# A change to a kernel

A Trainium2 kernel in raw Bass. Each change is traced through the code before it is run; then its result is given, and at the end why.

## The inputs

From the reference program:

~~~python
D_MODEL = 2048
BATCH = 1
SEQ = 512
DEPTH = 1
GRID_W = 64
HEAD_DIM = 128
MIX_WIDTH = D_MODEL
NA_WIDTH = MIX_WIDTH // 2
DA_WIDTH = MIX_WIDTH - NA_WIDTH
NA_HEADS = NA_WIDTH // HEAD_DIM
DA_HEADS = DA_WIDTH // HEAD_DIM
DA_QK_DIM = HEAD_DIM // 2
NA_WIN_ROWS_MAX = 8
NA_WIN_COLS = 16
T5_BUCKETS = 32
T5_MAX_DIST = 128
D_FF = -(-8 * D_MODEL // (3 * 256)) * 256
Q_BLOCK = 128
EPS = 1e-6
PROJ_WIDTH = 3 * NA_WIDTH + 2 * DA_HEADS * 2 * DA_QK_DIM + DA_WIDTH
kernel_name = "hybrid_na_diffattn_adaln_block"
_drawn_inputs = setup_inputs
def setup_inputs(seed: int = 0) -> dict:
    key = jax.random.key(seed)
    ks = jax.random.split(key, 20)
    f32 = jnp.float32
    D = D_MODEL
    nrm = lambda k, shape, s: jax.random.normal(k, shape, f32) * s
    return {
        "x": nrm(ks[0], (BATCH, SEQ, D), 1.0),
        "c": nrm(ks[1], (BATCH, D), 1.0),
        "w_ada": nrm(ks[2], (DEPTH, D, 6 * D), 0.5 * D ** -0.5),
        "b_ada": nrm(ks[3], (DEPTH, 6 * D), 0.01),
        "norm1_g": 1.0 + nrm(ks[4], (DEPTH, D), 0.02),
        "w_in": nrm(ks[5], (DEPTH, D, PROJ_WIDTH), D ** -0.5),
        "na_rpb": nrm(ks[6], (DEPTH, NA_HEADS, 2 * NA_WIN_ROWS_MAX - 1, 2 * NA_WIN_COLS - 1), 0.5),
        "na_out_g": 1.0 + nrm(ks[7], (DEPTH, NA_WIDTH), 0.02),
        "da_lambda": nrm(ks[8], (DEPTH, 4, DA_QK_DIM), 0.1),
        "da_subln_g": 1.0 + nrm(ks[9], (DEPTH, HEAD_DIM), 0.02),
        "t5_table": nrm(ks[10], (T5_BUCKETS, DA_HEADS), 0.5),
        "w_out": nrm(ks[11], (DEPTH, MIX_WIDTH, D), MIX_WIDTH ** -0.5),
        "norm2_g": 1.0 + nrm(ks[12], (DEPTH, D), 0.02),
        "w_gate": nrm(ks[13], (DEPTH, D, D_FF), D ** -0.5),
        "w_up": nrm(ks[14], (DEPTH, D, D_FF), D ** -0.5),
        "w_down": nrm(ks[15], (DEPTH, D_FF, D), D_FF ** -0.5),
        "final_g": 1.0 + nrm(ks[16], (D,), 0.02),
    }
def setup_inputs(seed=0):
    import zlib
    import numpy as np
    out = dict(_drawn_inputs(seed))
    spreads = {}
    factors = {'b_ada': 3.978,
     'norm1_g': 8.0,
     'na_out_g': 8.0,
     'da_lambda': 5.745,
     'da_subln_g': 8.0,
     't5_table': 2.825,
     'norm2_g': 8.0,
     'final_g': 2.906}
    for name, (base, spread) in spreads.items():
        noise = np.random.default_rng([zlib.crc32(name.encode()), seed]).standard_normal(out[name].shape)
        drawn = base * np.exp(spread * noise) if base else spread * noise
        out[name] = __import__('jax').numpy.asarray(drawn.astype(out[name].dtype))
    for name, factor in factors.items():
        out[name] = (out[name] * factor).astype(out[name].dtype)
    return out
~~~

## The kernel

This version passes the check below. Parts that the changes do not touch are left out, as marked.

~~~python
import math
from contextlib import ExitStack
import numpy as np
import concourse.bass as bass
from concourse import mybir
from concourse.alu_op_type import AluOpType as ALU
F32 = mybir.dt.float32
F32R = mybir.dt.float32r
ACT = mybir.ActivationFunctionType
AX = mybir.AxisListType
P = 128
D = 2048
S = 512
KT = D // P
QB = S // P
NH = 16
NAH = 8
GW = 64
WIN = 16
RR, RC = 15, 31
GR = S // GW
TC = GW // QB
SUB = 8
SW = SUB * GR
NSUB = GW // SUB
# ... lines 26 to 28 left out
FF = 5632
FT = FF // P
CH = 4
FC = FT // CH
HALF = KT // 2
PW = HALF * P
DK = (6, 5)
HS = S // 2
NPL = 4
FS = FT - NPL
NF = 7
# ... lines 40 to 45 left out
BW = 2 * (NAH - 1) * GW
RAW_A, RAW_B = 6, 4
FIRST = 2
KA, KB = 8, 5
# ... lines 50 to 55 left out
ADA_O = 72
MIX_POOL = 12
MLP0 = WO0 + 2 * KT
STR0 = MLP0 + 4 * NPL
# ... lines 60 to 65 stand in the diff
    b = np.where(n < 8, n, np.minimum(large, 15))
    return [int(np.argmax(b == t)) for t in range(16)] + [S]
def layer(nc, x, c, w_ada, b_ada, norm1_g, w_first, w_in, rpb, na_g, lam_p, sub_g, t5, w_out, norm2_g, w_gu, w_down,
          final_g, out):
    ctx = ExitStack()
    with ctx:
        def sb(name, cols, dt=F32, parts=P):
            return ctx.enter_context(nc.sbuf_tensor(name, [parts, cols], dt))
        def sem(name):
            return ctx.enter_context(nc.semaphore(name))
        def bank(name):
            return ctx.enter_context(nc.psum_tensor(name, [P, S], F32))
        h_at = (nc.sbuf_base + 31) // 32 * 32
        H_hi = sb("H_hi", KT * S, F32R)
        H_lo = sb("H_lo", KT * S, F32R)
        x_at = (nc.sbuf_base + 31) // 32 * 32
        X = sb("X", KT * S)
        W_hi = sb("W_hi", 2 * PW, F32R)
        W_lo = sb("W_lo", 2 * PW, F32R)
        raw_at = (nc.sbuf_base + 31) // 32 * 32
        raw = sb("raw", RAW_A * PW)
        W2_hi = nc.alloc_sbuf_tensor_at("W2_hi", [P, PW], F32R, offset=raw_at + RAW_B * PW * 4)
        W2_lo = nc.alloc_sbuf_tensor_at("W2_lo", [P, PW], F32R, offset=raw_at + (RAW_B + 1) * PW * 4)
        sq_at = (nc.sbuf_base + 31) // 32 * 32
# ... lines 90 to 108 left out
        sb("line_pad", (-((nc.sbuf_base + 31) // 32 * 32) % LINE) // 4 or 16)
        overlay = (nc.sbuf_base + 31) // 32 * 32
        assert overlay % LINE == 0 and x_at % LINE == 0
        att = sb("att", 8192)
        q_lo, k_lo = sb("q_lo", S, F32R), sb("k_lo", S, F32R)
        adar = sb("adar", 2 * 1024)
        csb = sb("csb", D)
        TW = HALF * HS
        def form_pair(name, hi_at, lo_at):
# ... lines 118 to 131 stand in the diff
        PT = [[split_att[:, S * (2 * i + w):S * (2 * i + w + 1)] for w in range(2)] for i in range(2)]
        q_hi, k_hi, V_hi = [split_att[:, S * i:S * (i + 1)] for i in (4, 5, 6)]
        vT = att[:, 13 * S:14 * S]
        V_low = nc.alloc_sbuf_tensor_at("V_low", [P, S], F32R, offset=x_at + (KT - 1) * S * 4)
# ... lines 136 to 140 left out
        first = [att[:, 1024 * s:1024 * s + 1024] for s in range(8)]
        mod_rows = [att[:, 2048 * s:2048 * s + 2048] for s in range(4)]
        sq1 = [sq[:, 0:S], sq[:, S:2 * S], gate, ftile]
        key_stage = [adar[:, S * s:S * s + S] for s in range(4)]
        key_land = raw[:, RAW_B * PW:RAW_B * PW + S]
        rpb_d = nc.dram_tensor("rpb_d", [2 * PAD + NAH * RR * RC], F32, kind="Internal")
# ... lines 147 to 154 stand in the diff
        key_banks = (Pb[1], Pb[0], Sb[0], Sb[1], Tb[0], Tb[1], Ob, Mb)
        c_banks = (Sb[0], Sb[1], Tb[0], Tb[1])
        raw_in = [sem(f"raw_in{i}") for i in range(RAW_A)]
        hi_done, lo_done = sem("hi_done"), sem("lo_done")
        used = sem("used")
# ... lines 160 to 192 left out
        na_scaled = sem("na_scaled")
        mix_hi, mix_ready, mix_ready_p = sem("mix_hi"), sem("mix_ready"), sem("mix_ready_p")
        x_new = sem("x_new")
        t_made, h2_hi = sem("t_made"), sem("h2_hi")
# ... lines 197 to 204 stand in the diff
        y_made, y_out = sem("y_made"), sem("y_out")
        def blocks(ap):
            return ap.rearrange("p (q t) -> p q t", t=P)
        def w_parts(slot):
            if slot < 2:
                return W_hi[:, slot * PW:slot * PW + PW], W_lo[:, slot * PW:slot * PW + PW]
            return W2_hi[:, :], W2_lo[:, :]
        def form_parts(slot):
            if slot < 2:
                hi, lo = w_parts(slot)
                return hi.rearrange("p (k c) -> p k c", c=HS), lo.rearrange("p (k c) -> p k c", c=HS)
            c0 = (slot - 3) * 4 * S
            return [h[:, c0:c0 + 4 * S].rearrange("p (k c) -> p k c", c=S)[:, :, HS:S] for h in (H_hi, H_lo)]
        def raw_part(slot):
# ... lines 219 to 232 stand in the diff
            return (hi, lo, full), k
        def f_home(t):
            triple, k = f_place(t)
# ... lines 236 to 247 left out
        def down_cols(q, by_row):
            return DK[down_piece(q, by_row)[0] % 2] * P
        def landings(slot, group):
            return 16 * group + 16 * (3, 3, 4, 4, 1 - NK, 1 - NK)[slot]
# ... lines 252 to 254 left out
        LATE_SLOTS = (2, 3, 0, 1)
# ... lines 256 to 265 left out
        def wait_before(eng, passed, what, value):
            eng.wait_ge(what, value)
# ... lines 268 to 296 left out
        def _(sp):
            def load(slot, src, cols):
                sp.dma_start(raw[:, slot * PW:slot * PW + cols], src).then_inc(raw_in[slot], 16)
            def load_head(p, w, each):
                piece = w + 2 * (each == 4 and w >= 2)
                if isinstance(p, int) and p < FIRST:
                    half, c0 = piece % 2, (3 * p + piece // 2) * P
# ... lines 304 to 355 left out
            def load_na_bias(a):
                for r in range(GR):
                    src = bass.AP(rpb_d, PAD + r * RC - SUB, [[RR * RC, NAH], [1, TC], [RC, GR], [1, 4 * SUB]])
# ... lines 359 to 399 left out
            for w in range(RAW_B):
                sp.wait_ge(lo_done, 6 * (NH - 1) + w + 1)
                load(w, w_out[PAIR_SRC[w]], PW)
            for j in range(4):
                sp.wait_ge(lo_done, WO0 + j + 1)
# ... lines 405 to 412 left out
            with sp.Fori(1, KT // 2 - 1) as i:
                for v in range(AO):
                    if v < 4:
                        sp.wait_ge(lo_done, 4 * i + (WO0 + v + 1))
# ... lines 417 to 419 left out
            for j in range(4):
                sp.wait_ge(lo_done, MLP0 - 4 + j + 1)
                load(j, w_gu[PAIR_SRC[j]], PW)
            with sp.Fori(1, NPL) as f:
                for j in range(4):
                    sp.wait_ge(lo_done, 4 * f + (MLP0 + j - 3))
                    load(j, w_gu[bass.ds(4 * f + j, 1)].rearrange("a p n -> (a p) n"), PW)
            def load_form(f, slot):
                load(slot, w_gu[bass.ds(4 * f + slot, 1)].rearrange("a p n -> (a p) n"), PW)
            for slot, j in ((0, 0), (2, 2), (3, 3), (1, 1)):
# ... lines 430 to 442 stand in the diff
                row = 2 * i + ((2 * c + p // 2) * KT + b)
# ... lines 444 to 454 stand in the diff
                sp.wait_ge(lo_done, down_no(0, 0, q - 3))
                load_down(0, 0, q)
            def load_pair(c, i, by_row=False):
                for q in range(8):
                    sp.wait_ge(lo_done, down_no(c, i, q - 3))
                    load_down(c, i, q, by_row)
# ... lines 461 to 470 left out
        def _(pe):
            def tile(bank, w, j, src_hi, src_lo, k, start, stop):
                wh, wl = w[0][:, j * P:j * P + P], w[1][:, j * P:j * P + P]
                xh, xl = src_hi[:, k * S:k * S + S], src_lo[:, k * S:k * S + S]
# ... lines 475 to 477 left out
            def piece(n, slot, bank, src_hi, src_lo, kts, last_k, between=()):
                pe.wait_ge(lo_done, n + 1)
                for j, k in enumerate(kts):
                    if j in between:
                        between[j]()
                    mm = tile(bank, w_parts(slot), j, src_hi, src_lo, k, k == 0, k == last_k)
                mm.then_inc(used, 1)
            def pair(n, banks, ready, between1=(), between2=()):
                for order, slots, n1, between in ((PAIR1, (0, 2), n, between1), (PAIR2, (1, 2), n + 2, between2)):
                    seen = set()
                    for i, (b, k) in enumerate(order):
                        if i in between:
                            between[i]()
                        if b not in seen:
                            pe.wait_ge(lo_done, n1 + b + 1)
# ... lines 493 to 495 left out
                        mm = tile(banks[b], w_parts(slots[b]), k % HALF, H_hi, H_lo, k, k == 0, k == KT - 1)
                        if k % HALF == HALF - 1:
                            mm.then_inc(used, 1)
            def half_kts(h):
                return range(HALF * h, HALF * h + HALF)
            def scores(a, kind, q):
# ... lines 502 to 507 left out
                for m in range(maps):
# ... lines 509 to 512 left out
                    cols = slice(q * P, q * P + P)
# ... lines 514 to 537 left out
            def weigh_na(a, g):
# ... lines 539 to 543 left out
                def part(v, out, c0, first=False, last=False):
# ... lines 545 to 651 left out
            pe.matmul(Mb[:, :], ones[:, :], rstd[:, :], start=False, stop=True).then_inc(sq_summed, 1)
# ... lines 653 to 655 left out
            for k in range(KT):
                pe.wait_ge(lo_done, k + 1)
                pe.wait_ge(h_ready, k + 1)
                for b in range(KA):
                    mm = tile(key_banks[b], w_parts(k % 2), b, H_hi, H_lo, k, k == 0, k == KT - 1)
                mm.then_inc(used, 1)
# ... lines 662 to 666 left out
            for h in range(2):
                head_piece(0, h, 4, {j: lambda k=k: pe.wait_ge(h_shifted, k + 1) for j, k in enumerate(half_kts(h))})
# ... lines 669 to 681 left out
            last = NH - 1
# ... lines 683 to 693 left out
            with pe.Fori(1, KT // 2) as i:
                for b in range(2):
                    m = 2 * i + b
                    pe.wait_ge(x_new, m - 1)
                    for h in range(2):
                        piece(2 * m + (WO0 + h), h, Tb[b], H_hi, H_lo, half_kts(h), KT - 1)
            col_sum(1)
            pair(MLP0, Pb, lambda k: pe.wait_ge(mlp_ready, k + 1))
            with pe.Fori(1, NPL) as f:
                for g in range(2):
                    pe.wait_ge(f_made if g else gated, f)
# ... lines 705 to 742 stand in the diff
            def down_pair(c, i, banks, banks_free, f_wait=False, by_row=False):
                for q in range(8):
                    p, b = down_piece(q, by_row)
                    if p == 0:
                        banks_free(b)
                    t0 = FD * c + (0, DK[0], FC, FC + DK[0])[p]
                    n = down_no(c, i, q)
                    pe.wait_ge(lo_done, n + 1)
                    wh, wl = w_parts(q % 2)
                    for j in range(DK[p % 2]):
                        t = t0 + j
                        if f_wait and b == 0:
                            pe.wait_ge(f_ready, t + 1)
                        hi, lo = wh[:, j * P:j * P + P], wl[:, j * P:j * P + P]
                        xh, xl, _ = f_home(t)
                        pe.matmul(banks[b][:, :], hi, xh, start=(p == 0 and j == 0), stop=False)
                        pe.matmul(banks[b][:, :], hi, xl, start=False, stop=False)
                        mm = pe.matmul(banks[b][:, :], lo, xh, start=False, stop=(p == 3 and j == DK[1] - 1))
# ... lines 761 to 768 stand in the diff
            with pe.Fori(1, HALF // 2) as j:
                two_pairs(0, j)
            two_pairs(1, 0, f_wait=True)
            with pe.Fori(1, HALF // 2 - 1) as j:
# ... lines 773 to 776 left out
        def _(act):
            def split(n, slot, raw_slot, count, cols=PW, slot_free=2):
                act.wait_ge(raw_in[raw_slot], count)
                if slot_free:
                    act.wait_ge(used, n + (1 - slot_free))
                act.activation(w_parts(slot)[0][:, 0:cols], raw[:, raw_slot * PW:raw_slot * PW + cols],
                               ACT.Copy).then_inc(hi_done, 1)
# ... lines 784 to 793 left out
            def take_out(p, w, each, views, what, scale):
                act.wait_ge(used, piece_no(p, w, each) + 1)
                act.activation(*views, ACT.Copy, scale=scale).then_inc(what, 1)
            def take_q(p, each, kind):
                take_out(p, 1, each, q_views(kind, q_hi, Pb[0][:, :]), q_high, -q_scale(kind))
            def take_v4(p, kind):
                if kind == "na":
                    last = NSUB - 1
                    dst, src = key_subs(vT, False), key_subs(Pb[1][:, :], True)
                    act.wait_ge(used, piece_no(p, 3, 4) + 1)
                    act.activation(dst[:, 0], src[:, last], ACT.Copy).then_inc(v_part, 1)
# ... lines 805 to 807 left out
            def take_turned_na(a, g):
# ... lines 809 to 811 left out
                act.activation(PN_hi[:, g * S:g * S + S], Tb[g][:, :], ACT.Copy).then_inc(t_high, 2)
            def take_turned(a, k):
# ... lines 814 to 816 left out
                act.activation(PT[k % 2][0], Tb[k % 2][:, :], ACT.Copy).then_inc(t_high, 1)
            def take_v_high(a):
                act.wait_ge(v_turned, a + 1)
                act.activation(V_hi, Mb[:, :], ACT.Copy).then_inc(v_high, 1)
# ... lines 821 to 1001 left out
            last = NH - 1
            def split_out(i, j, slot=None, slot_free=2):
                if j == 4:
                    i, j = i + 1, 0
                split(4 * i + (WO0 + j), j % 2 if slot is None else slot, j, landings(j, i + NH),
                      slot_free=slot_free)
# ... lines 1008 to 1040 left out
                    split_out(KT // 2, 3, 2)
            def split_gu(f, j, slot_free=2):
                split(MLP0 + 4 * f + j, j % 2, j, landings(j, f + GRP0), slot_free=slot_free)
            def t_high_half(u):
# ... lines 1045 to 1057 stand in the diff
            for f in range(1, NPL):
                for j in range(1, 4):
                    split_gu(f, j)
                    if 3 * f - 4 + j < HALF:
                        t_high_half(3 * f - 4 + j)
                act.wait_ge(used, MLP0 + 4 * f + 2)
                act.wait_ge(f_made, f)
                act.activation(gate, Pb[0][:, :], ACT.Silu).then_inc(gated, 1)
# ... lines 1066 to 1097 stand in the diff
                    f_landed(act, t)
                    hi, _, full = f_home(t)
                    act.activation(hi, full, ACT.Copy).then_inc(f_hi, 1)
            def split_down(c, i, q, by_row=False, slot_free=2):
                if isinstance(q, int) and q == 8:
# ... lines 1103 to 1114 stand in the diff
                split_down(0, 0, q)
                f_high(*ts)
            for q in range(1, 9):
                split_down(0, 1, q)
                if q <= 28 - FD:
                    f_high(FD + q - 1)
            def down_pair(c, i, by_row=False, end=9):
                for q in range(1, end):
                    split_down(c, i, q, by_row)
# ... lines 1124 to 1135 left out
        def _(dve):
            def split(n, slot, raw_slot, cols=PW):
                dve.wait_ge(hi_done, n + 1)
                hi, lo = w_parts(slot)
                dve.tensor_tensor(lo[:, 0:cols], raw[:, raw_slot * PW:raw_slot * PW + cols], hi[:, 0:cols].bitcast(F32),
                                  ALU.subtract).then_inc(lo_done, 1)
            def split_head(p, w, each):
                split(piece_no(p, w, each), w % 2, w)
            def dot(wt, acc, count_sem):
                half = acc % 2
# ... lines 1146 to 1504 left out
            def out_pair(i):
# ... lines 1506 to 1539 left out
                dve.tensor_copy(modp[:, bass.ds(AO * i + (64 + ADA_O - AO), AO)], st[:, 0:AO]).then_inc(kept, 1)
# ... lines 1541 to 1571 left out
            def split_gu(f, j):
                split(MLP0 + 4 * f + j, j % 2, j)
            def make_t(u):
                s0 = 6 * u
                half = slice(u * HS, u * HS + HS)
                for i, (dst, k) in enumerate(((Ea, u), (Eb, u + HALF))):
                    at = slice(k * S, k * S + S)
# ... lines 1579 to 1600 stand in the diff
            dve.wait_ge(gated, 1)
            dve.wait_ge(used, MLP0 + 4)
            dve.tensor_tensor(ftile, gate, Pb[1][:, :], ALU.mult).then_inc(f_made, 1)
            for f in range(1, NPL):
                for j in range(1, 4):
                    split_gu(f, j)
                    u = 3 * f - 4 + j
                    if u < HALF:
# ... lines 1609 to 1658 stand in the diff
                    dve.wait_ge(f_hi, t + 1)
                    hi, lo, full = f_home(t)
                    dve.tensor_tensor(lo, full, hi.bitcast(F32), ALU.subtract).then_inc(f_ready, 1)
            def split_down(c, i, q, by_row=False):
                if q == 8:
                    c, i, q = (c, i + 1, 0) if not isinstance(i, int) or i < HALF - 1 else (c + 1, 0, 0)
# ... lines 1665 to 1675 stand in the diff
                          (8, ())):
# ... lines 1677 to 1683 stand in the diff
                    f_low(FD + q - 1)
            for b in range(2):
                add_down(0, 1, b, Tb)
            def down_pair(c, i, banks, by_row=False):
                for q in range(1, 9):
                    if not (by_row and q == 8):
                        split_down(c, i, q, by_row)
                    if by_row and q == 6:
                        add_down(c, i, 0, banks, by_row)
                for b in range(1 if by_row else 0, 2):
                    add_down(c, i, b, banks, by_row)
# ... lines 1695 to 1712 left out
            for k in range(KT):
                xk = X[:, k * S:k * S + S]
                dve.scalar_tensor_tensor(xk, xk, gfin[:, k:k + 1], Mb[:, :], ALU.mult, ALU.mult).then_inc(y_made, 1)
        @block.gpsimd
        def _(pool):
# ... lines 1718 to 1732 left out
            for t in range(16):
                lo, hi = starts[t], starts[t + 1]
# ... lines 1735 to 1767 left out
            def da_bias(a):
                src = bass.AP(t5_d, 0, [[1024, NAH], [1, P], [1, BW]])
                pool.dma_start(bias, src[bass.ds(a - NAH, 1)].rearrange("a p u -> (a p) u")).then_inc(bias_in, 16)
            def add_square(k, n):
# ... lines 1772 to 1774 left out
                pool.tensor_tensor(sqacc[:, :], sqacc[:, :], sq[:, S:2 * S], ALU.add).then_inc(sq_added, 1)
# ... lines 1776 to 1795 left out
            for k in range(MIX_POOL):
                pool.wait_ge(mix_hi, k + 1)
                pool.tensor_tensor(H_lo[:, k * S:k * S + S], X[:, k * S:k * S + S], H_hi[:, k * S:k * S + S].bitcast(F32),
                                   ALU.subtract).then_inc(mix_ready_p, 1)
# ... lines 1800 to 1807 left out
            def store_f(f):
                pool.wait_ge(f_made, f + 1)
                pool.dma_start(f_d.ap()[bass.ds(f, 1)].rearrange("a p n -> (a p) n"), ftile).then_inc(f_stored, 16)
            def load_f(r, n_used):
                t0, t1 = F_RUNS[r]
                pool.wait_ge(used, n_used)
                pool.wait_ge(f_stored, 16 * t1)
                triple, k = f_place(t0)
                land = triple[2][:, k * S:(k + t1 - t0) * S].rearrange("p (t n) -> p t n", n=S)
# ... lines 1817 to 1823 stand in the diff
            pool.memset(sqacc[:, :], 0.0).then_inc(acc_zero, 1)
            for r, q in ((7, 2), (8, 2), (9, 4), (10, 4), (11, 6), (12, 6)):
                load_f(r, down_no(0, HALF - 1, q))
            pool.wait_ge(acc_zero, 3)
            with pool.Fori(0, KT - 1) as m:
# ... lines 1829 to 1870 left out
~~~

## The check

Each version is built for the chip and then run in the instruction-level simulator with its race detector on. The run must end, and the outputs must be finite and agree with the reference within bounds. A version can fail by a data race, a semaphore race, a deadlock, NaN or inf, wrong values, a read of memory that it has not written, or a refusal by the build. The simulator fills memory that was never written with NaN and refuses most reads of bytes that still belong to an earlier tile.

## Change 1, to the kernel above

~~~diff
--- before.py
+++ after.py
@@ -60,6 +60,9 @@
 DOWN0 = STR0 + NF * FS
 GRP0 = NH + KT // 2
 PAD = 64
+SPLIT_NO = {"A11": 0, "A22": 2, "S3": 3, "S2": 4, "S1": 5, "A12": 6, "S4": 8}
+FORM_SLOT = {"A11": 0, "A22": 1, "S2": 0, "S3": 3, "S1": 4, "A12": 1, "S4": 3}
+FORM_RAW = {"A11": 0, "A22": 3, "S2": 3, "S3": 0, "S1": 2, "A12": 1, "S4": 1}
 def bucket_starts():
     n = np.arange(S)
     large = 8 + np.floor(2 * np.log2(np.maximum(n, 1) / 8) + 1e-9).astype(int)
@@ -118,14 +121,22 @@
             hi = nc.alloc_sbuf_tensor_at(name + "_hi", [P, TW], F32R, offset=hi_at)
             lo = nc.alloc_sbuf_tensor_at(name + "_lo", [P, TW], F32R, offset=lo_at)
             return hi, lo, nc.alloc_sbuf_tensor_at(name + "_f", [P, TW], F32, offset=lo_at)
+        def both_parts(name, at, cols):
+            both = nc.alloc_sbuf_tensor_at(name, [P, 2 * cols], F32R, offset=at)
+            return both[:, :].rearrange("p (w c) -> p w c", w=2)
         T1, T2, T3 = [form_pair(f"T{i + 1}", overlay + 8 * i * TW, overlay + 8 * i * TW + 4 * TW) for i in range(3)]
         T4 = form_pair("T4", raw_at + RAW_B * PW * 4, sq_at)
+        assert sq_at == raw_at + RAW_B * PW * 4 + 4 * TW
+        T1w, T2w, T3w = [both_parts(f"T{i + 1}w", overlay + 8 * i * TW, TW) for i in range(3)]
+        T4w = both_parts("T4w", raw_at + RAW_B * PW * 4, TW)
+        Hw = both_parts("Hw", h_at, KT * S)
         tail = nc.alloc_sbuf_tensor_at("tail", [P, 4 * HS], F32, offset=overlay + 24 * TW)
         Ea, Eb = tail[:, 0:S], tail[:, S:2 * S]
-        p1s, u2, u3, u4 = [tail[:, HS * i:HS * i + HS] for i in range(4)]
+        p1s, u2, u3 = tail[:, 0:S], tail[:, 0:HS], tail[:, S:S + HS]
         H_f = nc.alloc_sbuf_tensor_at("H_f", [P, KT * S], F32, offset=h_at + KT * S * 4)
         gf = sb("gf", 2 * S)
         gate, ftile = gf[:, 0:S], gf[:, S:2 * S]
+        gate_a, gate_b = gate[:, 0:HS], gate[:, HS:S]
         E0 = [att[:, S * q:S * q + S] for q in range(4)]
         E1 = [att[:, S * (4 + q):S * (5 + q)] for q in range(2)]
         split_att = nc.alloc_sbuf_tensor_at("split_att", [P, 7 * S], F32R, offset=overlay + 6 * S * 4)
@@ -147,8 +158,9 @@
         t5_d = nc.dram_tensor("t5_d", [NAH, 1024], F32, kind="Internal")
         f_d = nc.dram_tensor("f_d", [FT, P, S], F32, kind="Internal")
         keys_d = nc.dram_tensor("keys_d", [NK, P, S], F32, kind="Internal")
-        Pb = [bank("P0"), bank("P1")]
-        Sb = [bank("S0"), bank("S1")]
+        PS = ctx.enter_context(nc.psum_tensor("PS", [P, 2 * S], F32))
+        Pb = [bank("P0"), PS[:, 0:S]]
+        Sb = [PS[:, S:2 * S], bank("S1")]
         Tb = [bank("T0"), bank("T1")]
         Ob = bank("O")
         Mb = bank("M")
@@ -197,8 +209,8 @@
         mlp_ready = sem("mlp_ready")
         gated, f_made, f_hi = sem("gated"), sem("f_made"), sem("f_hi")
         t_step, t_hi, t_lo = sem("t_step"), sem("t_hi"), sem("t_lo")
-        summed, p1_kept, u_made = sem("summed"), sem("p1_kept"), sem("u_made")
-        c12_made, gate_a, gate_b = sem("c12_made"), sem("gate_a"), sem("gate_b")
+        summed, p1_kept, b_kept, u_made = sem("summed"), sem("p1_kept"), sem("b_kept"), sem("u_made")
+        c11_made, c12_made, c2_made, silu_made = sem("c11_made"), sem("c12_made"), sem("c2_made"), sem("silu_made")
         f_stored, f_ready = sem("f_stored"), sem("f_ready")
         f_in = [sem(f"f_in{i}") for i in range(7)]
         dve_passed, pool_passed = sem("dve_passed"), sem("pool_passed")
@@ -219,14 +231,16 @@
             return raw[:, slot * PW:slot * PW + PW]
         def raw_form(slot):
             return raw_part(slot).rearrange("p (k c) -> p k c", c=HS)
-        FORM_SLOT = (0, 1, 3, 4, 0, 1, 3)
-        FORM_RAW = (0, 3, 0, 2, 3, 1, 1)
+        def nth(f):
+            return f - (NPL - 1)
+        def split_no(f, a):
+            return STR0 + 1 if isinstance(f, int) and f == NPL and a == "A11" else NF * f + (STR0 - NF * NPL + SPLIT_NO[a])
         def form_no(f, i):
             return NF * f + (STR0 - NF * NPL + i)
         def f_place(t):
             t = t if t < 28 else t - 28
             if t < 8 or 12 <= t < 16:
-                (hi, lo, full), k = (T3, T1, None, T2)[t // 4], t % 4
+                (hi, lo, full), k = (T2, T3, None, T1)[t // 4], t % 4
             else:
                 hi, lo, full = H_hi, H_lo, H_f
                 k = {2: t - 4, 4: t - 8, 5: t - 8, 6: t - 24}[t // 4]
@@ -430,13 +444,13 @@
                 sp.wait_ge(lo_done, STR0 - 4 + j + 1)
                 load_form(NPL, slot)
             with sp.Fori(NPL + 1, FT) as f:
-                sp.wait_ge(summed, 4 * f + (3 - 4 * (NPL + 1)))
+                sp.wait_ge(lo_done, split_no(f, "S3") - NF)
                 load_form(f, 0)
-                sp.wait_ge(lo_done, form_no(f, 4 - NF))
+                sp.wait_ge(lo_done, split_no(f, "S1") - NF)
                 load_form(f, 2)
                 sp.wait_ge(summed, 4 * f + (4 - 4 * (NPL + 1)))
                 load_form(f, 3)
-                sp.wait_ge(lo_done, form_no(f, 0))
+                sp.wait_ge(lo_done, split_no(f, "S4") - NF)
                 load_form(f, 1)
             def load_down(c, i, q, by_row=False):
                 p, b = down_piece(q, by_row)
@@ -444,11 +458,12 @@
                 k0 = DK[0] * P * (p % 2)
                 cols = down_cols(q, by_row)
                 load(q % 4, w_down[bass.ds(row, 1)].rearrange("a p n -> (a p) n")[:, k0:k0 + cols], cols)
-            sp.wait_ge(summed, 4 * FS - 1)
+            sp.wait_ge(lo_done, split_no(FT - 1, "S3"))
             load_down(0, 0, 0)
-            sp.wait_ge(lo_done, DOWN0)
+            sp.wait_ge(lo_done, split_no(FT - 1, "S1"))
+            load_down(0, 0, 2)
+            sp.wait_ge(lo_done, split_no(FT - 1, "S4"))
             load_down(0, 0, 1)
-            load_down(0, 0, 2)
             sp.wait_ge(summed, 4 * FS)
             load_down(0, 0, 3)
             for q in range(4, 8):
@@ -705,38 +720,41 @@
                     for h in range(2):
                         piece(4 * f + (MLP0 + 2 * g + h), h, Pb[g], H_hi, H_lo, half_kts(h), KT - 1)
             def column(src, k0, c0, step):
-                return [[a[:, (k0 + j) * step + c0:(k0 + j) * step + c0 + HS] for a in src[0:2]] for j in range(HALF)]
-            H = (H_hi, H_lo)
-            B11, B21, B22 = column(H, 0, 0, S), column(H, HALF, 0, S), column(H, HALF, HS, S)
-            T1c, T2c, T3c, T4c = [column(t, 0, 0, HS) for t in (T1, T2, T3, T4)]
-            def form(f, i, bank, rhs, start=True, reopen=False):
-                pe.wait_ge(lo_done, form_no(f, i + 1))
-                wh, wl = form_parts(FORM_SLOT[i])
-                out = bank[:, 0:HS]
+                return [src[:, :, (k0 + j) * step + c0:(k0 + j) * step + c0 + HS] for j in range(HALF)]
+            B11, B21, B22 = column(Hw, 0, 0, S), column(Hw, HALF, 0, S), column(Hw, HALF, HS, S)
+            T1c, T2c, T3c, T4c = [column(t, 0, 0, HS) for t in (T1w, T2w, T3w, T4w)]
+            def form(f, a, bank, rhs, start=True, reopen=False):
+                pe.wait_ge(lo_done, split_no(f, a))
+                wh, wl = form_parts(FORM_SLOT[a])
+                out = bank[:, 0:S].rearrange("p (w c) -> p w c", w=2)
                 for j in range(HALF):
                     hi, lo = [w[:, j // 2, (j % 2) * P:(j % 2) * P + P] for w in (wh, wl)]
-                    xh, xl = rhs[j]
-                    pe.matmul(out, hi, xh, start=start and j == 0, stop=False, skip_group_check=reopen)
-                    pe.matmul(out, hi, xl, start=False, stop=False, skip_group_check=reopen)
-                    mm = pe.matmul(out, lo, xh, start=False, stop=j == HALF - 1, skip_group_check=reopen)
+                    pe.matmul(out, hi, rhs[j], start=start and j == 0, stop=False, skip_group_check=reopen)
+                    mm = pe.matmul(out[:, 0, :], lo, rhs[j][:, 0, :], start=False, stop=j == HALF - 1,
+                                   skip_group_check=reopen)
                 mm.then_inc(used, 1)
             def product_set(f, first=False):
-                pe.wait_ge(gated, NPL) if first else pe.wait_ge(gate_a, f - NPL)
-                form(f, 0, Pb[0], B11, reopen=True)
+                pe.wait_ge(gated, NPL) if first else pe.wait_ge(c11_made, nth(f) - 1)
+                form(f, "A11", Pb[0], B11, reopen=True)
                 if first:
                     pe.wait_ge(f_made, NPL)
                     pe.wait_ge(t_lo, 4 * HALF)
                 else:
-                    pe.wait_ge(u_made, 5 * f - 5 * NPL)
-                form(f, 1, Pb[1], T4c)
-                form(f, 2, Sb[0], T3c)
-                form(f, 3, Sb[1], T1c)
-                form(f, 4, Tb[0], T2c)
-                pe.wait_ge(p1_kept, f - (NPL - 1))
-                form(f, 5, Pb[0], B21, start=False, reopen=True)
+                    pe.wait_ge(c2_made, 2 * f - 2 * NPL)
+                form(f, "A22", Pb[1], T4c)
                 if not first:
-                    pe.wait_ge(c12_made, f - NPL)
-                form(f, 6, Tb[1], B22)
+                    pe.wait_ge(u_made, 4 * f - (4 * NPL + 3))
+                form(f, "S2", Tb[0], T2c)
+                if not first:
+                    pe.wait_ge(u_made, 4 * f - 4 * NPL)
+                form(f, "S3", Sb[1], T3c)
+                if not first:
+                    pe.wait_ge(c12_made, 2 * f - 2 * NPL)
+                form(f, "S1", Sb[0], T1c, reopen=True)
+                pe.wait_ge(p1_kept, nth(f))
+                form(f, "A12", Pb[0], B21, start=False, reopen=True)
+                pe.wait_ge(c2_made, 2 * f - (2 * NPL - 2))
+                form(f, "S4", Sb[0], B22, start=False, reopen=True)
             product_set(NPL, True)
             with pe.Fori(NPL + 1, FT) as f:
                 product_set(f)
@@ -761,8 +779,8 @@
                     mm.then_inc(used, 1)
             def added(c, i):
                 return lambda b: pe.wait_ge(x_new, 2 * i + (KT * (c + 1) - 3 + b))
-            down_pair(0, 0, Sb, lambda b: pe.wait_ge(u_made, 5 * FS), f_wait=True)
-            down_pair(0, 1, Tb, lambda b: pe.wait_ge(c12_made, FS))
+            down_pair(0, 0, (Ob, Mb), lambda b: pe.wait_ge(u_made, 4 * FS - 3), f_wait=True)
+            down_pair(0, 1, Tb, lambda b: pe.wait_ge(u_made, 4 * FS - 3))
             def two_pairs(c, j, f_wait=False, by_row=False):
                 down_pair(c, 2 * j, Sb, added(c, 2 * j), f_wait)
                 down_pair(c, 2 * j + 1, Tb, added(c, 2 * j + 1), by_row=by_row)
@@ -1045,13 +1063,13 @@
                 for i, t in enumerate((T1, T3, T2, T4)):
                     act.wait_ge(t_step, 6 * u + 3 + i)
                     act.activation(t[0][:, u * HS:u * HS + HS], t[2][:, u * HS:u * HS + HS], ACT.Copy).then_inc(t_hi, 1)
-            def split_form(f, i, what, value, free):
+            def split_form(f, a, what, value, free):
                 act.wait_ge(what, value)
                 act.wait_ge(used, free)
-                act.activation(form_parts(FORM_SLOT[i])[0], raw_form(FORM_RAW[i]), ACT.Copy).then_inc(hi_done, 1)
-            def split_loaded(f, i, free):
-                slot = FORM_RAW[i]
-                split_form(f, i, raw_in[slot], landings(slot, f + GRP0), free)
+                act.activation(form_parts(FORM_SLOT[a])[0], raw_form(FORM_RAW[a]), ACT.Copy).then_inc(hi_done, 1)
+            def split_loaded(f, a, free):
+                slot = FORM_RAW[a]
+                split_form(f, a, raw_in[slot], landings(slot, f + GRP0), free)
             split_gu(1, 0, 4)
             act.wait_ge(used, MLP0 + 3)
             act.activation(gate, Pb[0][:, :], ACT.Silu).then_inc(gated, 1)
@@ -1066,32 +1084,39 @@
                 if f < NPL - 1:
                     split_gu(f + 1, 0)
                 else:
-                    split_loaded(NPL, 0, STR0 - 1)
-            def silu_11(f):
+                    split_loaded(NPL, "A11", STR0 - 1)
+            split_loaded(NPL, "A22", STR0)
+            def keep_p1(f, first):
+                act.wait_ge(used, form_no(f, 1))
+                if not first:
+                    act.wait_ge(c12_made, 2 * f - (2 * NPL + 1))
+                act.activation(p1s, Pb[0][:, 0:S], ACT.Copy).then_inc(p1_kept, 1)
+            def keep_11(f):
                 act.wait_ge(used, form_no(f, 6))
                 act.wait_ge(f_made, f)
-                act.activation(gate[:, 0:HS], Pb[0][:, 0:HS], ACT.Silu).then_inc(gate_a, 1)
-            def silu_12(f):
-                act.wait_ge(c12_made, f - (NPL - 1))
-                act.activation(gate[:, HS:S], u4, ACT.Silu).then_inc(gate_b, 1)
-            def product_set(f, first=False):
+                act.activation(gate_a, Pb[0][:, HS:S], ACT.Copy).then_inc(b_kept, 1)
+            def silu(f):
+                act.wait_ge(c11_made, nth(f))
+                act.wait_ge(c12_made, 2 * f - (2 * NPL - 2))
+                act.activation(gate, gate, ACT.Silu).then_inc(silu_made, 1)
+            def product_set(f, first=False, last=False):
+                split_form(f, "S3", summed, 4 * f + (1 - 4 * NPL), form_no(f, 0))
+                split_form(f, "S2", summed, 4 * f + (3 - 4 * NPL), form_no(f, 1))
+                split_form(f, "S1", summed, 4 * f + (2 - 4 * NPL), form_no(f, 0))
+                keep_p1(f, first)
+                split_loaded(f, "A12", form_no(f, 2))
                 if not first:
-                    split_loaded(f, 0, form_no(f, -2))
-                    silu_11(f - 1)
-                split_loaded(f, 1, form_no(f, 0 if first else -1))
-                split_form(f, 2, summed, 4 * f + (1 - 4 * NPL), form_no(f, 0))
-                if not first:
-                    silu_12(f - 1)
-                split_form(f, 3, summed, 4 * f + (2 - 4 * NPL), form_no(f, 0))
-                act.wait_ge(used, form_no(f, 1))
-                if not first:
-                    act.wait_ge(u_made, 5 * f - (5 * NPL + 4))
-                act.activation(p1s, Pb[0][:, 0:HS], ACT.Copy).then_inc(p1_kept, 1)
-                split_form(f, 4, summed, 4 * f + (3 - 4 * NPL), form_no(f, 1))
-                split_loaded(f, 5, form_no(f, 2))
-                split_form(f, 6, summed, 4 * f + (4 - 4 * NPL), form_no(f, 3))
+                    silu(f - 1)
+                if last:
+                    split_down(0, 0, 0, slot_free=5)
+                else:
+                    split_loaded(f + 1, "A11", form_no(f, 3))
+                split_form(f, "S4", summed, 4 * f + (4 - 4 * NPL), form_no(f, 4))
+                keep_11(f)
+                if not last:
+                    split_loaded(f + 1, "A22", form_no(f, 6))
             product_set(NPL, True)
-            with act.Fori(NPL + 1, FT) as f:
+            with act.Fori(NPL + 1, FT - 1) as f:
                 product_set(f)
             def f_high(*ts):
                 for t in ts:
@@ -1103,12 +1128,11 @@
                     c, i, q = (c, i + 1, 0) if not isinstance(i, int) or i < HALF - 1 else (c + 1, 0, 0)
                 split(down_no(c, i, q), q % 2, q % 4, 16 * (2 * i + (8 * 2 * c + FT + GRP0 + q // 4)) + landings(q % 4, 0),
                       down_cols(q, by_row), slot_free)
-            split_down(0, 0, 0, slot_free=3)
-            silu_11(FT - 1)
-            f_high(0, 1, 2, 3)
+            product_set(FT - 1, last=True)
+            f_high(0, 1)
             split_down(0, 0, 1, slot_free=3)
-            f_high(4, 5)
-            silu_12(FT - 1)
+            f_high(2, 3, 4, 5)
+            silu(FT - 1)
             f_high(6, 7)
             for q, ts in ((2, (8, 9, 10)), (3, (11, 12, 13)), (4, (14, 15, 16)), (5, (17, 18, 19)), (6, (20, 21)), (7, ()),
                           (8, ())):
@@ -1579,22 +1603,22 @@
                     dve.tensor_tensor(dst, H_hi[:, at].bitcast(F32), H_lo[:, at].bitcast(F32), ALU.add).then_inc(t_step, 1)
                 b11, b12, b21, b22 = Ea[:, 0:HS], Ea[:, HS:S], Eb[:, 0:HS], Eb[:, HS:S]
                 dve.wait_ge(t_step, s0 + 1)
-                dve.tensor_tensor(T1[2][:, half], b12, b11, ALU.subtract).then_inc(t_step, 1)
+                dve.tensor_tensor(T1[2][:, half], b11, b12, ALU.subtract).then_inc(t_step, 1)
                 dve.wait_ge(t_step, s0 + 2)
                 dve.tensor_tensor(T3[2][:, half], b22, b12, ALU.subtract).then_inc(t_step, 1)
                 dve.wait_ge(t_step, s0 + 3)
-                dve.tensor_tensor(T2[2][:, half], b22, T1[2][:, half], ALU.subtract).then_inc(t_step, 1)
+                dve.tensor_tensor(T2[2][:, half], b22, T1[2][:, half], ALU.add).then_inc(t_step, 1)
                 dve.wait_ge(t_step, s0 + 5)
-                dve.tensor_tensor(T4[2][:, half], b21, T2[2][:, half], ALU.subtract).then_inc(t_step, 1)
+                dve.tensor_tensor(T4[2][:, half], T2[2][:, half], b21, ALU.subtract).then_inc(t_step, 1)
             def t_low(u):
                 half = slice(u * HS, u * HS + HS)
                 for i, (hi, lo, full) in enumerate((T1, T3, T2, T4)):
                     dve.wait_ge(t_hi, 4 * u + i + 1)
                     dve.tensor_tensor(lo[:, half], full[:, half], hi[:, half].bitcast(F32), ALU.subtract).then_inc(t_lo, 1)
-            def split_form(f, i):
-                dve.wait_ge(hi_done, form_no(f, i + 1))
-                hi, lo = form_parts(FORM_SLOT[i])
-                dve.tensor_tensor(lo, raw_form(FORM_RAW[i]), hi.bitcast(F32), ALU.subtract).then_inc(lo_done, 1)
+            def split_form(f, a):
+                dve.wait_ge(hi_done, split_no(f, a))
+                hi, lo = form_parts(FORM_SLOT[a])
+                dve.tensor_tensor(lo, raw_form(FORM_RAW[a]), hi.bitcast(F32), ALU.subtract).then_inc(lo_done, 1)
             def add_raw(dst, a, b):
                 dve.tensor_tensor(raw_part(dst), raw_part(a), raw_part(b), ALU.add).then_inc(summed, 1)
             split_gu(1, 0)
@@ -1609,50 +1633,97 @@
                         make_t(u)
                     if 0 < u <= HALF:
                         t_low(u - 1)
-                split_gu(f + 1, 0) if f < NPL - 1 else split_form(NPL, 0)
+                split_gu(f + 1, 0) if f < NPL - 1 else split_form(NPL, "A11")
                 dve.wait_ge(gated, f + 1)
                 dve.wait_ge(used, MLP0 + 4 * f + 4)
                 dve.wait_ge(f_stored, 16 * f)
                 dve.tensor_tensor(ftile, gate, Pb[1][:, :], ALU.mult).then_inc(f_made, 1)
-            def c_12(f):
+            def halves(ap):
+                return ap.rearrange("p (w c) -> p w c", w=2)
+            def u_2(f):
+                dve.wait_ge(used, form_no(f, 3))
+                dve.wait_ge(p1_kept, nth(f))
+                dve.tensor_tensor(p1s, Tb[0][:, 0:S], p1s, ALU.subtract).then_inc(u_made, 1)
+            def u_2_fold(f):
+                dve.wait_ge(u_made, 4 * f - (4 * NPL - 1))
+                dve.tensor_tensor(u2, p1s[:, 0:HS], p1s[:, HS:S], ALU.add).then_inc(u_made, 1)
+            def u_3a(f):
+                dve.wait_ge(used, form_no(f, 4))
+                dve.wait_ge(u_made, 4 * f - (4 * NPL - 2))
+                dve.tensor_tensor(u3, u2, Sb[1][:, 0:HS], ALU.subtract).then_inc(u_made, 1)
+            def u_3b(f):
+                dve.wait_ge(u_made, 4 * f - (4 * NPL - 3))
+                dve.tensor_tensor(u3, u3, Sb[1][:, HS:S], ALU.subtract).then_inc(u_made, 1)
+            def c_2(f):
+                up, part = halves(ftile), PS[:, :].rearrange("p (w h c) -> p w h c", w=2, h=2)
+                dve.wait_ge(used, form_no(f, 5))
+                dve.wait_ge(u_made, 4 * f - (4 * NPL - 4))
+                dve.wait_ge(f_stored, 16 * f)
+                dve.tensor_tensor(up, u3.unsqueeze(1).broadcast_to([P, 2, HS]), part[:, :, 0, :], ALU.subtract)\
+                    .then_inc(c2_made, 1)
+                dve.wait_ge(c2_made, 2 * f - (2 * NPL - 1))
+                dve.tensor_tensor(up, up, part[:, :, 1, :], ALU.subtract).then_inc(c2_made, 1)
+            def c_11(f):
+                dve.wait_ge(b_kept, nth(f))
+                dve.tensor_tensor(gate_a, gate_a, Pb[0][:, 0:HS], ALU.add).then_inc(c11_made, 1)
+            def c_12a(f):
                 dve.wait_ge(used, form_no(f, 7))
-                dve.wait_ge(u_made, 5 * f - 5 * (NPL - 1))
-                dve.tensor_tensor(u4, Tb[1][:, 0:HS], u4, ALU.subtract).then_inc(c12_made, 1)
+                dve.wait_ge(u_made, 4 * f - (4 * NPL - 4))
+                dve.tensor_tensor(gate_b, Sb[0][:, 0:HS], u2, ALU.subtract).then_inc(c12_made, 1)
+            def c_12b(f):
+                dve.wait_ge(c12_made, 2 * f - (2 * NPL - 1))
+                dve.tensor_tensor(gate_b, gate_b, Sb[0][:, HS:S], ALU.add).then_inc(c12_made, 1)
             def f_product(f):
-                dve.wait_ge(gate_a, f - (NPL - 1))
-                dve.wait_ge(gate_b, f - (NPL - 1))
+                dve.wait_ge(silu_made, nth(f))
+                dve.wait_ge(c2_made, 2 * f - (2 * NPL - 2))
                 dve.tensor_tensor(ftile, ftile, gate, ALU.mult).then_inc(f_made, 1)
-            def product_set(f, first=False):
-                g5 = 5 * f - 5 * NPL
-                if not first:
-                    split_form(f, 0)
+            def sum_3(f):
                 dve.wait_ge(raw_in[2], landings(2, f + GRP0))
                 add_raw(0, 0, 2)
-                split_form(f, 1)
+            def sum_1(f):
+                dve.wait_ge(raw_in[3], landings(3, f + GRP0))
+                add_raw(2, 2, 3)
+            def sum_2(f):
+                dve.wait_ge(summed, 4 * f - (4 * NPL - 2))
+                add_raw(3, 3, 0)
+            def sum_4(f):
+                dve.wait_ge(summed, 4 * f - (4 * NPL - 3))
+                add_raw(1, 1, 3)
+            def product_set(f, first=False, last=False):
+                split_form(f, "S3")
                 if not first:
-                    c_12(f - 1)
-                add_raw(2, 2, 3)
+                    c_12a(f - 1)
+                split_form(f, "S2")
+                split_form(f, "S1")
+                if not first:
+                    c_12b(f - 1)
+                split_form(f, "A12")
+                u_2(f)
                 if not first:
                     f_product(f - 1)
-                split_form(f, 2)
-                add_raw(3, 3, 0)
-                split_form(f, 3)
-                split_form(f, 4)
-                split_form(f, 5)
-                add_raw(1, 1, 3)
-                split_form(f, 6)
-                dve.wait_ge(used, form_no(f, 5))
-                dve.wait_ge(p1_kept, f - (NPL - 1))
-                dve.tensor_tensor(u2, Tb[0][:, 0:HS], p1s, ALU.subtract).then_inc(u_made, 1)
-                dve.wait_ge(u_made, g5 + 1)
-                dve.tensor_tensor(u3, u2, Sb[0][:, 0:HS], ALU.subtract).then_inc(u_made, 1)
-                dve.tensor_tensor(u4, u2, Sb[1][:, 0:HS], ALU.add).then_inc(u_made, 1)
-                dve.wait_ge(u_made, g5 + 2)
-                dve.wait_ge(f_stored, 16 * f)
-                dve.tensor_tensor(ftile[:, 0:HS], u3, Pb[1][:, 0:HS], ALU.add).then_inc(u_made, 1)
-                dve.tensor_tensor(ftile[:, HS:S], u3, Sb[1][:, 0:HS], ALU.add).then_inc(u_made, 1)
+                u_2_fold(f)
+                sum_4(f)
+                u_3a(f)
+                if last:
+                    split(DOWN0 - 1, 0, 0, down_cols(0, False))
+                else:
+                    split_form(f + 1, "A11")
+                u_3b(f)
+                split_form(f, "S4")
+                c_2(f)
+                if not last:
+                    sum_3(f + 1)
+                c_11(f)
+                if not last:
+                    sum_1(f + 1)
+                    split_form(f + 1, "A22")
+                    sum_2(f + 1)
+            sum_3(NPL)
+            sum_1(NPL)
+            split_form(NPL, "A22")
+            sum_2(NPL)
             product_set(NPL, True)
-            with dve.Fori(NPL + 1, FT) as f:
+            with dve.Fori(NPL + 1, FT - 1) as f:
                 product_set(f)
             def f_low(*ts):
                 for t in ts:
@@ -1665,11 +1736,12 @@
                 split(down_no(c, i, q), q % 2, q % 4, down_cols(q, by_row))
             def add_down(c, i, b, banks, by_row=False):
                 update_x(2 * i + b, banks[b], 5 * KT, down_no(c, i, 4 * b + 4 if by_row else 7 + b))
-            split_down(0, 0, 0)
-            f_low(0, 1, 2, 3)
+            product_set(FT - 1, last=True)
+            f_low(0, 1)
             split_down(0, 0, 1)
-            f_low(4, 5)
-            c_12(FT - 1)
+            f_low(2, 3, 4, 5)
+            c_12a(FT - 1)
+            c_12b(FT - 1)
             f_low(6, 7)
             f_product(FT - 1)
             for q, ts in ((2, (8, 9, 10)), (3, (11, 12, 13)), (4, (14, 15, 16)), (5, (17, 18, 19)), (6, (20, 21)), (7, ()),
@@ -1677,7 +1749,7 @@
                 split_down(0, 0, q)
                 f_low(*ts)
             for b in range(2):
-                add_down(0, 0, b, Sb)
+                add_down(0, 0, b, (Ob, Mb))
             for q in range(1, 9):
                 split_down(0, 1, q)
                 if q <= 28 - FD:
@@ -1817,7 +1889,7 @@
                 pool.dma_start(land, f_d.ap()[t0:t1].rearrange("t p n -> p t n")).then_inc(f_in[r % 7], 16)
             with pool.Fori(0, FT - 1) as f:
                 store_f(f)
-            for r, n in enumerate((DOWN0 - 4, DOWN0 - 3, DOWN0 - 3, DOWN0 - 2, DOWN0, DOWN0, DOWN0)):
+            for r, n in enumerate((DOWN0 - 4, DOWN0 - 3, DOWN0 - 2, DOWN0 - 2, DOWN0, DOWN0, DOWN0)):
                 load_f(r, n)
             store_f(FT - 1)
             pool.wait_ge(x_new, KT + 1)
~~~

### Trace

1. Hunks in order.
- Tables `SPLIT_NO`, `FORM_SLOT`, `FORM_RAW`.
- Views `T1w`..`T4w` and `Hw`; `p1s` widened over `u2`, `u4` gone; `gate_a`, `gate_b` become slices.
- PSUM: `PS` holds `Pb[1]` and `Sb[0]`.
- Semaphores: adds `b_kept`, `c11_made`, `c2_made`, `silu_made`; drops two.
- `split_no`, `nth`; `f_place` homes permuted.
- SP: new waits for raw and down loads.
- PE: `form` streams both parts as 512 columns, order A11, A22, S2, S3, S1, A12, S4; first down pair on `(Ob, Mb)`.
- ACT: new split order, `keep_p1`, `keep_11`, whole-gate `silu`, last set peeled.
- DVE: signs of T1, T2, T4; new sums and combinations.
- Pool: one `load_f` count.

2. Algebra. Raw 0..3 hold G1, G2, U1, U2 (gate, up). Sums: raw0=G1+U1, raw2=U1+U2, raw3=U2+raw0, raw1=G2+raw3. Let T1=b11-b12, T2=b22+T1, T3=b22-b12, T4=T2-b21. Banks: P1=G1·b11, Tb0=raw3·T2, Sb1=raw0·T3, Sb0=raw2·T1, Pb1=U2·T4. u2=Tb0-P1 and u3=u2-Sb1. u3 reduces to U1·b11+U2·(b22+b11-b12). Minus Pb1 gives U1·b11+U2·b21, the left up half. Minus Sb0 gives U1·b12+U2·b22, the right half. Right gate: Sb0 plus raw1·b22 minus u2 leaves G1·b12+G2·b22. The left is P1+G2·b21. All signs agree.

3. Parts. `form` puts hi·xh and hi·xl in columns 0:256 and 256:512, then adds lo·xh to the first half. Does each reader fold both? `u_2_fold`, `u_3a`/`u_3b`, the two `c_2` operations, `keep_11`+`c_11`, and `c_12a`/`c_12b` each do.

4. Addresses. `Hw` is H_hi then H_lo, 8192 columns each. TW=2048, so lo sits 8192 bytes after hi, as `both_parts` assumes; T4 is guarded by the new assert. B11, B21 and B22 avoid rows k<8, right half, where slots 3 and 4 live.

5. PSUM. PS has two banks and six single banks follow: eight. Each matmul output is 2 KiB in one bank. The Trainium skill's PSUM page says `first_mm` clears its whole bank: S1 starts Sb0 only, and S4 adds over set bits. A11/A12 do the same in Pb0. Does the lo matmul's stop on only half the columns matter? The skill says `last_mm` has no effect on hardware; how the group check treats it is not shown. A22, S2 and S3 keep that check active, yet each opens its bank afresh and ends with a stop in it. No failure follows from the lines.

6. DVE operands. Each new operation has at most one PSUM tensor; `c_2` reads PS plus SBUF. In-place outputs such as `p1s` and `u2` align element for element. The broadcast of `u3` is a zero step on an input.

7. Split numbering. ACT and DVE start with A11, A22 as STR0+1, +2. Set f=4 continues S3 3, S2 4, S1 5, A12 6, A11' 7, S4 8, A22' 9. Set 5 starts S3 at 10. `split_no(5,"A11")`=STR0+7 and `split_no(4,"A11")` takes the special +1. In set 43, A12 is DOWN0-1, the down piece 0 is DOWN0, S4 is DOWN0+1. DVE's `split(DOWN0 - 1, 0, 0, ...)` waits `hi_done` DOWN0, and down piece 1 waits DOWN0+2. PE waits DOWN0+1 for piece 0, which is late but safe.

8. Weight slots. S2 over A11: used form 1. A12 over A22: form 2. A11' over S2: form 3. S4 over S3: form 4. A22' over A12: form 6. S3 and S1 over the previous set: form 0. Down piece 0 has `slot_free=5`, used DOWN0-4, which is S2's end; piece 1 at DOWN0-1 is A12's end.

9. Raw slots. For f=5, raw0 reloads after S3 of f=4; `sum_2` read raw0 earlier on DVE. Raw2 reloads after S1, raw3 after summed 4, raw1 after S4. `summed` runs 1 to 4 as sum_3, sum_1, sum_2, sum_4; ACT waits 1, 3, 2, 4 for S3, S2, S1, S4. Could `sum_2` overwrite raw3 under ACT's A22 read? `split_form` A22 stands before it and waits `hi_done`. A12 guards raw1 likewise.

10. Banks, set 5. A11 waits c11_made 1, which needed b_kept 1. A22 waits c2_made 2, S2 u_made 1, S3 u_made 4, S1 c12_made 2. A12 waits p1_kept 2 and S4 c2_made 4, so Sb0 is combined before P3 is added. At f=24 the waits are 20, 40, 77, 80, 40, 21, 42; at 43, 39, 78, 153, 156, 78, 40, 80. All match their producers.

11. Scratch. `keep_p1(5)` overwrites u2: c12_made≥1 is `c_12a(4)`, the last reader. First trip: p1s is Ea, and ACT has already waited t_step through 48. `keep_11(5)` waits f_made 5, after `f_product(4)`. `gate_b` is written by `c_12a` after the earlier product on DVE. `c_2` waits f_stored 16f, released by `f_product(f-1)`.

12. Is there a cycle in set 5? PE's A11 needs c_11(4), already queued. DVE S3, then c_12a(4), which only needs S4(4); S2, S1, c_12b(4), then A12 needs A22 on PE. ACT's keep_p1 needs c_12a(4), placed before A12 on DVE. `silu(4)` needs c_12b(4), also earlier. DVE's f_product needs silu(4), which ACT reaches after A12. u_3a needs S3, whose PE wait is u_made 4 of set 4. c_2 needs S1; c_11 needs A12 and keep_11. The loop advances. SP's S4 wait comes after summed 4 and before nothing that S4 needs.

13. Tail. Act and dve loop 5..42 then do 43; PE and SP loop 5..43. `split_down` is defined before the peeled call. T2 frees at DOWN0-4, T3 at -3, T1 and slot 4 (H blocks 4..7) at -2, remaining H by DOWN0; the permuted homes and counts match if runs go by fours. `F_RUNS` is left out, but the old counts fit that same reading. ACT's f_high(2..5) precedes silu and DVE's f_low(2..5) precedes c_12, with no circular need.

14. Down banks. Ob and Mb are idle by then; Tb0's last read is u_made 4·40-3=157, the wait used. Sb is next written at i=2 after x_new 17, past c_12b on DVE.

15. No fault was found. The riskiest access is S4's accumulation into `Sb[0]` beside `c_2`'s read of it; `pe.wait_ge(c2_made, 2 * f - (2 * NPL - 2))` closes it. Residual doubt lies in the group check and unseen uses of the banks. The forecast is a pass.

Verdict before the run: it passes the check (chance of passing: 85 in 100).

### Result

The version read memory that it had not written, or went out of bounds.

~~~text
RuntimeError: Attempt to read data for sbuf tensor Hw_67 (id: 62) accessed memory that's potentially conflicting with
  - H_hi (line 76, 
~~~

## Trying a fix

The message is cut after `H_hi (line 76,`. It refuses a read through `Hw` of bytes that belong to `H_hi`; the tensor number in `Hw_67` and id 62 name the reader. `Hw = both_parts("Hw", h_at, KT * S)` allocates a second tensor over `H_hi` and `H_lo`. All printed writes go through those two names and none through `Hw`, so the first `form`, A11 with `B11`, reads bytes that another tensor owns. Step 4 checked addresses only. `T1w` to `T4w` repeat the slip: ACT and DVE write `T*_hi` and `T*_lo`, PE would read the wide tensor. A repair must give writer and reader one tensor. Making the parts slices of the wide allocation does so at every use; changing the reads would split the 512-column stream.

~~~diff
--- before.py
+++ after.py
@@ -80,6 +80,6 @@
             return ctx.enter_context(nc.psum_tensor(name, [P, S], F32))
         h_at = (nc.sbuf_base + 31) // 32 * 32
-        H_hi = sb("H_hi", KT * S, F32R)
-        H_lo = sb("H_lo", KT * S, F32R)
+        H_both = sb("H_both", 2 * KT * S, F32R)
+        H_hi, H_lo = H_both[:, 0:KT * S], H_both[:, KT * S:2 * KT * S]
         x_at = (nc.sbuf_base + 31) // 32 * 32
         X = sb("X", KT * S)
@@ -118,17 +118,13 @@
         csb = sb("csb", D)
         TW = HALF * HS
-        def form_pair(name, hi_at, lo_at):
-            hi = nc.alloc_sbuf_tensor_at(name + "_hi", [P, TW], F32R, offset=hi_at)
-            lo = nc.alloc_sbuf_tensor_at(name + "_lo", [P, TW], F32R, offset=lo_at)
-            return hi, lo, nc.alloc_sbuf_tensor_at(name + "_f", [P, TW], F32, offset=lo_at)
-        def both_parts(name, at, cols):
-            both = nc.alloc_sbuf_tensor_at(name, [P, 2 * cols], F32R, offset=at)
-            return both[:, :].rearrange("p (w c) -> p w c", w=2)
-        T1, T2, T3 = [form_pair(f"T{i + 1}", overlay + 8 * i * TW, overlay + 8 * i * TW + 4 * TW) for i in range(3)]
-        T4 = form_pair("T4", raw_at + RAW_B * PW * 4, sq_at)
+        def form_pair(name, at):
+            both = nc.alloc_sbuf_tensor_at(name + "_both", [P, 2 * TW], F32R, offset=at)
+            full = nc.alloc_sbuf_tensor_at(name + "_f", [P, TW], F32, offset=at + 4 * TW)
+            wide = both[:, :].rearrange("p (w c) -> p w c", w=2)
+            return (both[:, 0:TW], both[:, TW:2 * TW], full), wide
+        (T1, T1w), (T2, T2w), (T3, T3w) = [form_pair(f"T{i + 1}", overlay + 8 * i * TW) for i in range(3)]
         assert sq_at == raw_at + RAW_B * PW * 4 + 4 * TW
-        T1w, T2w, T3w = [both_parts(f"T{i + 1}w", overlay + 8 * i * TW, TW) for i in range(3)]
-        T4w = both_parts("T4w", raw_at + RAW_B * PW * 4, TW)
-        Hw = both_parts("Hw", h_at, KT * S)
+        T4, T4w = form_pair("T4", raw_at + RAW_B * PW * 4)
+        Hw = H_both[:, :].rearrange("p (w c) -> p w c", w=2)
         tail = nc.alloc_sbuf_tensor_at("tail", [P, 4 * HS], F32, offset=overlay + 24 * TW)
         Ea, Eb = tail[:, 0:S], tail[:, S:2 * S]
~~~

Every split part and its wide view now come from one tensor, so PE reads what ACT and DVE wrote under the same owner. Addresses and the space total are unchanged: 65536 bytes for H, 16384 for each T. `H_f` and the `T*_f` tensors still alias the low halves, as before. New risk: left-out lines may need a tensor handle where `H_hi` is now a view. The half-width `stop` and the new waits were hidden behind this read, which keeps some doubt. Chance of passing: 77 in 100.

The patched version passed the check.

The run confirms that one tensor per hi/lo pair cures the fault for the check, with no new order and no overlap given up; the patched version was not run on a chip. By the printed lines the addresses, the instructions and the waits stay as they were: the patch only quiets the check, and the program does the same as before. It also shows that the half-width `stop`, the new waits and the left-out uses of `H_hi` pass here. Mending `T1w` to `T4w` was not tested alone. "All printed writes" is too wide: `load_f` later writes H bytes through `H_f`.

## Why change 1 failed

The rule comes from the check: for most reads, bytes written last under one tensor may not be read under another, even at equal addresses. Before the change the old `column` took its slices from the same `H_hi`, `H_lo` and T parts that ACT, DVE and Pool wrote, so writer and reader always shared a tensor.

On a chip. Only the checker objects to this; by the code and the pages no harm to the result on a chip follows (not run).

On a chip. Only the checker objects to this; by the code and the pages no harm to the result on a chip follows (not run).

The trace in hindsight. Step 4 went wrong. It closed on the address arithmetic, as if equal addresses made a legal read, and never asked under which name the bytes were last written. One sentence of step 5 is also false, without bearing on the result: only the matmuls with `hi` write 2 KiB, while those with `lo` write `out[:, 0, :]`, which is 1 KiB, still in one bank. The older overlays at fixed offsets show the habit to look for: `make_t` writes `T1[2]` (full), `t_low` reads it and writes `lo` over the same bytes, and the old matmuls read `lo`.

Step 15 ranked the accumulation into `Sb[0]` as riskiest, although the wide views were the accesses with no writer. Its doubt about the group check, and step 13's reading of the left-out `F_RUNS`, did not turn into faults: the patched version passed with both untouched.

To carry over. When a change adds an overlay tensor at an existing offset and moves reads or writes to it, check for each read of those bytes that the last write before it went through the same tensor, directly or through a slice of it; matching addresses do not satisfy this simulator.
